# A change to a kernel

A Trainium2 kernel in Tile. Each change is traced through the code before it is run; then its result is given, and at the end why.

## The inputs

From the reference program:

~~~python
D_MODEL = 1024
BATCH = 1
SEQ = 256
DEPTH = 2
CHUNK = 64
Q_BLOCK = 128
ROPE_THETA = 10000.0
RMS_EPS = 1e-6
A_HEADS = D_MODEL // 128
A_HEAD_DIM = 64
D_A = A_HEADS * A_HEAD_DIM
IDX_HEADS = 8
IDX_DIM = 32
TOPK_MAX = 256
B_HEADS = D_MODEL // 256
B_HEAD_DIM = 64
D_B = B_HEADS * 2 * B_HEAD_DIM
D_MIX = D_A + D_B
D_FF = -(-8 * D_MODEL // (3 * 256)) * 256
IN_SPLITS = (D_A, D_A, D_A, IDX_HEADS * IDX_DIM, IDX_DIM, IDX_HEADS, D_B, D_B, D_B)
D_IN = D_A * 3 + IDX_HEADS * IDX_DIM + IDX_DIM + IDX_HEADS + D_B * 3
kernel_name = "hybrid_dsa_diffattn_swiglu_trunk"
_drawn_inputs = setup_inputs
def setup_inputs(seed: int = 0) -> dict:
    key = jax.random.key(seed)
    ks = jax.random.split(key, 14)
    f32 = jnp.float32
    nrm = lambda k, shape, fan_in: jax.random.normal(k, shape, f32) * (fan_in ** -0.5)
    gain = lambda k, shape: 1.0 + 0.02 * jax.random.normal(k, shape, f32)
    return {
        "x": jax.random.normal(ks[0], (BATCH, SEQ, D_MODEL), f32),
        "w_in": nrm(ks[1], (DEPTH, D_MODEL, D_IN), D_MODEL),
        "w_out": nrm(ks[2], (DEPTH, D_MIX, D_MODEL), D_MIX),
        "g_mix": gain(ks[3], (DEPTH, D_MODEL)),
        "lam_q1": 0.1 * jax.random.normal(ks[4], (DEPTH, B_HEAD_DIM), f32),
        "lam_k1": 0.1 * jax.random.normal(ks[5], (DEPTH, B_HEAD_DIM), f32),
        "lam_q2": 0.1 * jax.random.normal(ks[6], (DEPTH, B_HEAD_DIM), f32),
        "lam_k2": 0.1 * jax.random.normal(ks[7], (DEPTH, B_HEAD_DIM), f32),
        "g_subln": gain(ks[8], (DEPTH, 2 * B_HEAD_DIM)),
        "g_ffn": gain(ks[9], (DEPTH, D_MODEL)),
        "w_gate": nrm(ks[10], (DEPTH, D_MODEL, D_FF), D_MODEL),
        "w_up": nrm(ks[11], (DEPTH, D_MODEL, D_FF), D_MODEL),
        "w_down": nrm(ks[12], (DEPTH, D_FF, D_MODEL), D_FF),
        "g_final": gain(ks[13], (D_MODEL,)),
    }
def setup_inputs(seed=0):
    import zlib
    import numpy as np
    out = dict(_drawn_inputs(seed))
    spreads = {}
    factors = {'g_subln': 3.045, 'g_final': 7.645, 'g_ffn': 4.888}
    for name, (base, spread) in spreads.items():
        noise = np.random.default_rng([zlib.crc32(name.encode()), seed]).standard_normal(out[name].shape)
        drawn = base * np.exp(spread * noise) if base else spread * noise
        out[name] = jnp.asarray(drawn.astype(out[name].dtype))
    for name, factor in factors.items():
        out[name] = (out[name] * factor).astype(out[name].dtype)
    return out
~~~

## The kernel

This version passes the check below. Lines that stand in the diff are not repeated here, as marked.

~~~python
# ... lines 1 to 5 stand in the diff
from concourse.masks import make_identity
from concourse._compat import with_exitstack
F32 = mybir.dt.float32
F32R = mybir.dt.float32r
BF16 = mybir.dt.bfloat16
I32 = mybir.dt.int32
# ... lines 12 to 17 stand in the diff
DEPTH = 2
CHUNK = 64
DFF = 2816
KT = D // P
# ... lines 22 to 71 stand in the diff
        src, kts, c0, n = chunks[c]
        t = pool.tile([P, len(kts), n], F32, tag="wraw", bufs=3, name=f"wraw{c}")
        nc.sync.dma_start(t, src[kts[0] * P:(kts[-1] + 1) * P, c0:c0 + n].rearrange("(k p) n -> p k n", p=P))
        raw[c] = t
# ... lines 76 to 82 stand in the diff
            nc.scalar.copy(hi, raw[c][:, s:s + step])
# ... lines 84 to 92 stand in the diff
        while state["split"] <= min(c + ahead_split, len(chunks) - 1):
            split(state["split"])
            state["split"] += 1
    def mm3(ps, act, kt, w, first, last):
        hi, lo = act[kt]
        whi, wlo = w
# ... lines 99 to 134 stand in the diff
        y = small(n, name + "y0")
        nc.vector.tensor_scalar(y.bitcast(I32), v.bitcast(I32), 1, None, op0=ALU.arith_shift_right)
        nc.vector.tensor_scalar(y.bitcast(I32), y.bitcast(I32), -1.0, float(0x5F3759DF), op0=ALU.mult, op1=ALU.add)
        for i in range(3):
            t = small(n, f"{name}t{i}")
            if n == 1:
                nc.vector.tensor_scalar(t, y, y, half, op0=ALU.mult, op1=ALU.mult)
            else:
                nc.vector.tensor_tensor(t, y, y, op=ALU.mult)
                nc.vector.tensor_tensor(t, t, half, op=ALU.mult)
            y2 = small(n, f"{name}y{i + 1}")
# ... lines 146 to 168 stand in the diff
        for h in range(2):
            junk = pool.tile([P, 512], BF16, tag="sqjunk", name=f"sq_{name}{h}")
            nc.scalar.activation(junk, X[b][:, h * 512:(h + 1) * 512], AF.Square, accum_out=ss[:, h:h + 1])
        v = small(1, f"ms_{name}")
# ... lines 173 to 190 stand in the diff
    def rope_evac(ps, r, b, nh, hd, name):
        n = nh * hd
        hh = hd // 2
        t0 = 0 if hd == 64 else 128
        raw_ = pool.tile([P, 512], F32, tag="rp0", bufs=2, name=f"rp0_{name}")
        nc.scalar.activation(raw_[:, :n], ps[:, :n], AF.Copy, scale=r)
        a = pool.tile([P, 512], F32, tag="rp1", bufs=2, name=f"rp1_{name}")
        cosb = rope_sb[:, b, t0:t0 + hd].unsqueeze(1).to_broadcast([P, nh, hd])
        sinb = rope_sb[:, b, t0 + hd:t0 + 2 * hd].rearrange("p (t d) -> p t d", t=2).unsqueeze(1).to_broadcast([P, nh, 2, hh])
        nc.vector.tensor_tensor(a[:, :n].rearrange("p (h d) -> p h d", h=nh),
                                raw_[:, :n].rearrange("p (h d) -> p h d", h=nh), cosb, op=ALU.mult)
        c = pool.tile([P, 512], F32, tag="rp2", bufs=2, name=f"rp2_{name}")
# ... lines 203 to 220 stand in the diff
            nc.scalar.activation(v, ps, AF.Copy, scale=r)
            T[nm, b] = v
# ... lines 223 to 266 stand in the diff
            nc.vector.tensor_tensor_reduce(out=p[:, i, :nk], in0=ps[:, i, :nk], in1=mask[:, :nk], scale=-0.125,
                                           scalar=3.0e38, op0=ALU.add, op1=ALU.min, accum_out=mx[:, i:i + 1])
        for i in range(2):
            nc.scalar.activation(p[:, i, :nk], p[:, i, :nk], AF.Exp, scale=-1.0, bias=mx[:, i:i + 1],
                                 accum_out=sm[:, i:i + 1])
# ... lines 272 to 289 stand in the diff
            nc.vector.tensor_scalar(nl, r1, neglam[:, L:L + 1], None, op0=ALU.mult)
            for i in range(2):
# ... lines 292 to 303 stand in the diff
        nc.vector.tensor_reduce(v, sq, axis=AX.X, op=ALU.add)
        nc.vector.tensor_scalar(v, v, 1.0 / P, EPS, op0=ALU.mult, op1=ALU.add)
# ... lines 306 to 438 stand in the diff
    for dim in (64, 32):
        pos = np.arange(S, dtype=np.float32)
        inv = np.float32(10000.0) ** (-np.arange(0, dim, 2, dtype=np.float32) / np.float32(dim))
        ang = (pos[:, None] * inv[None, :].astype(np.float32)).astype(np.float32)
        c, s = np.cos(ang), np.sin(ang)
        cols += [c, c, -s, s]
    return np.ascontiguousarray(np.concatenate(cols, axis=1).astype(np.float32))
_OUT = ((1, 256, 1024), "float32")
def kernel(x, w_in, w_out, g_mix, lam_q1, lam_k1, lam_q2, lam_k2, g_subln, g_ffn, w_gate, w_up, w_down, g_final):
    import numpy as np
    import concourse.bacc as bacc
    from concourse.bass_utils import run_bass_kernel_spmd
# ... lines 451 to 457 stand in the diff
    arrays, args = {}, []
    for name, a in ins.items():
        a = np.ascontiguousarray(a)
        arrays[f"in_{name}_dram"] = a
        args.append(nc.dram_tensor(f"in_{name}_dram", a.shape, mybir.dt.from_np(a.dtype), kind="ExternalInput").ap())
    args.append(nc.dram_tensor("out_0_dram", _OUT[0], mybir.dt.from_np(np.dtype(_OUT[1])), kind="ExternalOutput").ap())
    with tile.TileContext(nc) as tc:
        tile_hybrid_trunk(tc, *args)
    r = run_bass_kernel_spmd(nc, [arrays], core_ids=[0])
    return r.results[0]["out_0_dram"]
~~~

## The check

Each version is built for the chip and then run in the instruction-level simulator with its race detector on. The run must end, and the outputs must be finite and agree with the reference within bounds. A version can fail by a data race, a semaphore race, a deadlock, NaN or inf, wrong values, a read of memory that it has not written, or a refusal by the build. The simulator fills memory that was never written with NaN and refuses most reads of bytes that still belong to an earlier tile. Tile gives a tile its slot at its first write; tiles of one tag take their slots in the order in which the code first writes them, while other ready work may be reordered; a deadlock over slots is found when the kernel is built.

## Change 1, to the kernel above

~~~diff
--- before.py
+++ after.py
@@ -1,5 +1,4 @@
 import math
-from contextlib import ExitStack
 import concourse.bass as bass
 import concourse.tile as tile
 from concourse import mybir
@@ -12,6 +11,7 @@
 AF = mybir.ActivationFunctionType
 ALU = mybir.AluOpType
 AX = mybir.AxisListType
+ENG = mybir.EngineType
 P = 128
 D = 1024
 S = 256
@@ -22,50 +22,99 @@
 NB = S // P
 COL = {"qa": 0, "ka": 512, "va": 1024, "idx": 1536, "qb": 1832, "kb": 2344, "vb": 2856}
 NCOL = {"qa": 512, "ka": 512, "va": 512, "idx": 296, "qb": 512, "kb": 512, "vb": 512}
+GROUPS = ("idx", "qb", "kb", "vb", "qa", "ka", "va")
 TOPK = 64
 BIG = 1.0e30
 TAKEN = -3.0e38
 EPS = 1e-6
+class Weave:
+    def __init__(self):
+        self.now = 0.0
+        self.ev = {}
+        self.threads = []
+    def spend(self, cost):
+        self.now += cost
+    def done(self, name, delay=0.0):
+        self.ev[name] = self.now + delay
+    def spawn(self, gen):
+        self.threads.append([gen, (self.now, ())])
+    def _ready(self, cond):
+        t, names = cond
+        for n in names:
+            if n not in self.ev:
+                return None
+            t = max(t, self.ev[n])
+        return t
+    def _step(self, gen):
+        try:
+            delay, names = next(gen)
+        except StopIteration:
+            return None
+        return (self.now + delay, names)
+    def run(self, main):
+        cond = (self.now, ())
+        while True:
+            stepped = False
+            for th in self.threads:
+                r = self._ready(th[1])
+                if r is not None and r <= self.now:
+                    th[1] = self._step(th[0])
+                    if th[1] is None:
+                        self.threads.remove(th)
+                    stepped = True
+                    break
+            if stepped:
+                continue
+            r = self._ready(cond) if cond is not None else None
+            if r is not None and r <= self.now:
+                cond = self._step(main)
+                continue
+            if cond is None and not self.threads:
+                return
+            times = [self._ready(th[1]) for th in self.threads] + [r]
+            times = [t for t in times if t is not None]
+            assert times, "nothing can go on"
+            self.now = max(self.now, min(times))
 @with_exitstack
 def tile_hybrid_trunk(ctx, tc, x, w_in, w_out, g_mix, lam, g_subln, g_ffn, w_gate, w_up, w_down,
                       g_final, rope, out):
     nc = tc.nc
     pool = ctx.enter_context(tc.tile_pool(name="pool", bufs=1))
     psum = ctx.enter_context(tc.tile_pool(name="psum", bufs=1, space=bass.MemoryType.PSUM))
-    def acc_bank(name):
-        return psum.tile([P, 512], F32, tag="acc", bufs=4, name=name)
-    def att_bank(name):
-        return psum.tile([P, 512], F32, tag="att", bufs=4, name=name)
+    W = Weave()
+    def bank(name):
+        return psum.tile([P, 512], F32, tag="bank", bufs=8, name=name)
     def small(n, name, dt=F32):
         return pool.tile([P, n], dt, tag=f"small{n}", bufs=24, name=name)
-    X = [pool.tile([P, D], F32, tag=f"x{b}", name=f"x{b}") for b in range(NB)]
-    for h in range(2):
-        nc.sync.dma_start(X[0][:, h * 512:(h + 1) * 512], x[0, 0:P, h * 512:(h + 1) * 512])
-    def load_gain(vec, name):
-        g = pool.tile([P, D], F32, tag="gain", bufs=1, name=name)
-        nc.scalar.dma_start(g, vec.partition_broadcast(P))
-        return g
-    g_next = load_gain(g_mix[0], "gmix0")
-    ident = pool.tile([P, P], F32, tag="ident", name="ident")
-    make_identity(nc, ident)
     NSUB = 1024
     chunks = []
-    def add_chunk(src, kts, c0, nc_):
-        chunks.append((src, kts, c0, nc_))
+    plan = {}
+    def add_chunk(src, kts, c0, n):
+        chunks.append((src, kts, c0, n))
         return len(chunks) - 1
-    class Group:
-        pass
-    plan = {}
     for L in range(DEPTH):
-        for nm in ("idx", "qb", "kb", "vb", "qa", "ka", "va"):
-            plan[L, nm] = [add_chunk(w_in[L], range(k, k + 4), COL[nm], NCOL[nm]) for k in (0, 4)]
-        plan[L, "out"] = [add_chunk(w_out[L], range(k, k + 2), 0, D) for k in (4, 6, 0, 2)]
+        for nm in GROUPS:
+            steps = ((0, 2), (2, 4), (4, 8)) if (L == 0 and nm == "idx") else ((0, 4), (4, 8))
+            for a, e in steps:
+                c = add_chunk(w_in[L], range(a, e), COL[nm], NCOL[nm])
+                for k in range(a, e):
+                    plan[L, nm, k] = c
+        for a in (4, 6, 0, 2):
+            c = add_chunk(w_out[L], range(a, a + 2), 0, D)
+            for k in (a, a + 1):
+                plan[L, "out", k] = c
         for j in range(6):
             n = min(512, DFF - j * 512)
             step = 4 if n == 512 else 8
             for nm, w in (("gate", w_gate), ("up", w_up)):
-                plan[L, nm, j] = [add_chunk(w[L], range(k, k + step), j * 512, n) for k in range(0, KT, step)]
-        plan[L, "down"] = [add_chunk(w_down[L], range(k, k + 2), 0, D) for k in range(0, DFF // P, 2)]
+                for a in range(0, KT, step):
+                    c = add_chunk(w[L], range(a, a + step), j * 512, n)
+                    for k in range(a, a + step):
+                        plan[L, nm, j, k] = c
+        for a in range(0, DFF // P, 2):
+            c = add_chunk(w_down[L], range(a, a + 2), 0, D)
+            for k in (a, a + 1):
+                plan[L, "down", k] = c
     raw = {}
     parts = {}
     def load(c):
@@ -76,7 +125,6 @@
     def split(c):
         src, kts, c0, n = chunks[c]
         step = max(1, NSUB // n) if n != 296 else 2
-        subs = []
         for s in range(0, len(kts), step):
             hi = pool.tile([P, step, n], F32R, tag="whi", bufs=6, name=f"whi{c}_{s}")
             lo = pool.tile([P, step, n], F32R, tag="wlo", bufs=6, name=f"wlo{c}_{s}")
@@ -84,9 +132,8 @@
             nc.vector.tensor_tensor(lo, raw[c][:, s:s + step], hi.bitcast(F32), op=ALU.subtract)
             for i in range(step):
                 parts[c, kts[s + i]] = (hi[:, i], lo[:, i])
-            subs.append((hi, lo))
     state = {"load": 0, "split": 0}
-    def ensure(c, ahead_load, ahead_split):
+    def ensure(c, ahead_load=3, ahead_split=1):
         while state["load"] <= min(c + ahead_load, len(chunks) - 1):
             load(state["load"])
             state["load"] += 1
@@ -99,36 +146,63 @@
         nc.tensor.matmul(ps, hi, whi, start=first, stop=False)
         nc.tensor.matmul(ps, hi, wlo, start=False, stop=False)
         nc.tensor.matmul(ps, lo, whi, start=False, stop=last)
+        W.spend(3 * max(0.107, 0.216 * ps.shape[-1] / 512))
+    def transpose(o, i):
+        nc.tensor.transpose(o, i, ident)
+        W.spend(0.107)
+    ROWS = 2 * DEPTH * KT + DEPTH + 2 * DEPTH
+    rows = pool.tile([ROWS, P], F32, tag="rows", name="rows")
+    X = [pool.tile([P, D], F32, tag=f"x{b}", name=f"x{b}") for b in range(NB)]
+    nc.sync.dma_start(X[0], x[0, 0:P, :])
+    nc.scalar.dma_start(rows[0:DEPTH * KT], g_mix.rearrange("l (k p) -> (l k) p", p=P))
+    nc.scalar.dma_start(rows[DEPTH * KT:2 * DEPTH * KT], g_ffn.rearrange("l (k p) -> (l k) p", p=P))
+    c0 = 2 * DEPTH * KT
+    nc.scalar.dma_start(rows[c0:c0 + DEPTH], g_subln)
+    nc.scalar.dma_start(rows[c0 + DEPTH:ROWS], lam.rearrange("l a d -> (l a) d"))
+    ensure(0, 1, -1)
+    nc.sync.dma_start(X[1], x[0, P:2 * P, :])
+    ensure(0, 2, -1)
     rope_sb = pool.tile([P, NB, 192], F32, tag="rope", name="rope_sb")
-    lam_sb = pool.tile([P, DEPTH, 4, 64], F32, tag="lamv", name="lam_sb")
-    gsub_sb = pool.tile([P, DEPTH], F32, tag="gsub", name="gsub_sb")
+    nc.sync.dma_start(rope_sb, rope.rearrange("(b p) c -> p b c", p=P))
+    warm = pool.tile([P, 512], BF16, tag="warm", name="warm")
+    nc.vector.memset(warm, 0.0)
+    ident = pool.tile([P, P], F32, tag="ident", name="ident")
+    make_identity(nc, ident)
+    ones = pool.tile([P, P], F32, tag="ones", name="ones")
+    nc.gpsimd.memset(ones, 1.0)
     smask = pool.tile([P, NB, S], F32, tag="smask", name="smask")
+    nc.gpsimd.memset(smask, 0.0)
+    for b in range(NB):
+        nc.gpsimd.memset(smask[0:CHUNK, b, (2 * b + 1) * CHUNK:], -BIG)
+        if (2 * b + 2) * CHUNK < S:
+            nc.gpsimd.memset(smask[CHUNK:, b, (2 * b + 2) * CHUNK:], -BIG)
+    gT = pool.tile([P, ROWS], F32, tag="gT", name="gT")
     neglam = pool.tile([P, DEPTH], F32, tag="neglam", name="neglam")
-    def early_loads():
-        nc.scalar.dma_start(rope_sb, rope.rearrange("(b p) c -> p b c", p=P))
-        nc.sync.dma_start(X[1], x[0, P:2 * P, :])
-        nc.gpsimd.dma_start(lam_sb.rearrange("p a b c -> p (a b c)"),
-                            lam.rearrange("a b c -> (a b c)").partition_broadcast(P))
-        for L in range(DEPTH):
-            nc.gpsimd.dma_start(gsub_sb[:, L:L + 1], g_subln[L].rearrange("(p o) -> p o", o=1))
-    def constants():
-        nc.gpsimd.memset(smask, 0.0)
-        for b in range(NB):
-            nc.gpsimd.memset(smask[0:CHUNK, b, (2 * b + 1) * CHUNK:], -BIG)
-            if (2 * b + 2) * CHUNK < S:
-                nc.gpsimd.memset(smask[CHUNK:, b, (2 * b + 2) * CHUNK:], -BIG)
+    def gcol(kind, L, k=0):
+        c = {"mix": L * KT + k, "ffn": DEPTH * KT + L * KT + k, "sub": 2 * DEPTH * KT + L}[kind]
+        return gT[:, c:c + 1]
+    def gain_columns():
+        wm = bank("warmup")
+        for i in range(10):
+            nc.tensor.matmul(wm, warm[:, :P], warm, start=True, stop=True)
+        pg = bank("gT")
+        nc.tensor.transpose(pg[:, :ROWS], rows, ident[:ROWS, :ROWS])
+        nc.vector.tensor_copy(gT, pg[:, :ROWS])
+    def lambdas():
+        lv = gT[:, c0 + DEPTH:ROWS].rearrange("p (l a) -> p l a", a=2)
+        pr = small(2, "lamprod")
+        nc.vector.tensor_tensor(pr, lv[:, :, 0], lv[:, :, 1], op=ALU.mult)
+        pl = bank("lam")
+        for i in range(2):
+            nc.tensor.matmul(pl[:, 2 * i:2 * i + 2], ones[64 * i:64 * i + 64, :], pr[64 * i:64 * i + 64, :],
+                             start=True, stop=True)
+        e = small(4, "lamexp")
+        nc.scalar.activation(e, pl[:, :4], AF.Exp)
         for L in range(DEPTH):
             lam_init = 0.8 - 0.6 * math.exp(-0.3 * L)
-            d = small(2, f"lamdot{L}")
-            junk = pool.tile([P, 64], F32, tag="lamjunk", name=f"lamjunk{L}")
-            for i in range(2):
-                nc.vector.scalar_tensor_tensor(junk, lam_sb[:, L, 2 * i], 1.0, lam_sb[:, L, 2 * i + 1],
-                                               op0=ALU.mult, op1=ALU.mult, accum_out=d[:, i:i + 1])
-            e = small(2, f"lamexp{L}")
-            nc.scalar.activation(e, d, AF.Exp)
-            nc.vector.scalar_tensor_tensor(neglam[:, L:L + 1], e[:, 1:2], -lam_init, e[:, 0:1],
+            nc.vector.scalar_tensor_tensor(neglam[:, L:L + 1], e[:, 2 + L:3 + L], -lam_init, e[:, L:L + 1],
                                            op0=ALU.add, op1=ALU.subtract)
-            nc.vector.tensor_scalar(gsub_sb[:, L:L + 1], gsub_sb[:, L:L + 1], 1.0 - lam_init, None, op0=ALU.mult)
+            nc.vector.tensor_scalar(gcol("sub", L), gcol("sub", L), 1.0 - lam_init, None, op0=ALU.mult)
     def rsqrt(v, n, name):
         half = small(n, name + "h")
         nc.vector.tensor_scalar(half, v, 0.5, None, op0=ALU.mult)
@@ -146,23 +220,22 @@
             nc.vector.scalar_tensor_tensor(y2, t, 1.5, y, op0=ALU.subtract, op1=ALU.mult, reverse0=True)
             y = y2
         return y
-    def transpose_split(src, name, scale=None):
-        n = src.shape[1] // P
-        pt = att_bank(f"pt_{name}").rearrange("p (k t) -> p k t", k=4)
-        for k in range(n):
-            nc.tensor.transpose(pt[:, k], src[:, k * P:(k + 1) * P], ident)
-        return split_psum(pt[:, :n], name, scale=scale)
-    def split_psum(pt, name, scale=None, tag="act", bufs=16):
+    def split_psum(pt, name, scales=None, tag="act", bufs=12):
         n = pt.shape[1]
         hi = pool.tile([P, 4, P], F32R, tag=tag if isinstance(tag, str) else tag[0], bufs=bufs, name=f"hi_{name}")
         lo = pool.tile([P, 4, P], F32R, tag=tag if isinstance(tag, str) else tag[1], bufs=bufs, name=f"lo_{name}")
-        if scale is None:
+        if scales is None:
             nc.scalar.copy(hi[:, :n], pt)
             nc.vector.tensor_tensor(lo[:, :n], pt, hi[:, :n].bitcast(F32), op=ALU.subtract)
+        elif len(scales) == 1:
+            nc.scalar.activation(hi[:, :n], pt, AF.Copy, scale=scales[0])
+            nc.vector.scalar_tensor_tensor(lo[:, :n], pt, scales[0], hi[:, :n].bitcast(F32),
+                                           op0=ALU.mult, op1=ALU.subtract)
         else:
-            nc.scalar.activation(hi[:, :n], pt, AF.Copy, scale=scale)
-            nc.vector.scalar_tensor_tensor(lo[:, :n], pt, scale, hi[:, :n].bitcast(F32),
-                                           op0=ALU.mult, op1=ALU.subtract)
+            for k in range(n):
+                nc.scalar.activation(hi[:, k], pt[:, k], AF.Copy, scale=scales[k])
+                nc.vector.scalar_tensor_tensor(lo[:, k], pt[:, k], scales[k], hi[:, k].bitcast(F32),
+                                               op0=ALU.mult, op1=ALU.subtract)
         return [(hi[:, k], lo[:, k]) for k in range(n)]
     def norm_rstd(b, name):
         ss = small(2, f"ss_{name}")
@@ -173,18 +246,24 @@
         nc.vector.tensor_tensor(v, ss[:, 0:1], ss[:, 1:2], op=ALU.add)
         nc.vector.tensor_scalar(v, v, 1.0 / D, EPS, op0=ALU.mult, op1=ALU.add)
         return rsqrt(v, 1, f"rs_{name}")
-    def norm_T(b, g, name):
-        act = []
+    acts = {}
+    rstd = {}
+    def norm(kind, L, b, wait):
+        key = (kind, L, b)
+        acts[key] = []
         for h in range(2):
-            xg = pool.tile([P, 512], F32, tag="xg", bufs=2, name=f"xg_{name}{h}")
-            nc.vector.tensor_tensor(xg, X[b][:, h * 512:(h + 1) * 512], g[:, h * 512:(h + 1) * 512], op=ALU.mult)
-            act += transpose_split(xg, f"{name}{h}")
-        return act
+            yield wait[h], ()
+            pt = bank(f"pt_{kind}{L}{b}{h}").rearrange("p (k t) -> p k t", k=4)
+            for k in range(4):
+                transpose(pt[:, k], X[b][:, (4 * h + k) * P:(4 * h + k + 1) * P])
+            acts[key] += split_psum(pt, f"{kind}{L}{b}{h}", scales=[gcol(kind, L, 4 * h + k) for k in range(4)])
+            W.done(("act",) + key + (h,), 1.3)
+        rstd[key] = norm_rstd(b, f"{kind}{L}{b}")
     T = {}
     def matT(t, n, name, tag):
-        pt = att_bank(f"ptq_{name}").rearrange("p (k t) -> p k t", k=4)
+        pt = bank(f"ptq_{name}").rearrange("p (k t) -> p k t", k=4)
         for k in range(n):
-            nc.tensor.transpose(pt[:, k], t[:, k * P:(k + 1) * P], ident)
+            transpose(pt[:, k], t[:, k * P:(k + 1) * P])
         o = pool.tile([P, 4, P], F32, tag=tag, bufs=2, name=f"T_{name}")
         nc.scalar.copy(o[:, :n], pt[:, :n])
         return o
@@ -203,18 +282,20 @@
         nc.vector.tensor_tensor(c[:, :n].rearrange("p (h t d) -> p h t d", h=nh, t=2),
                                 raw_[:, :n].rearrange("p (h t d) -> p h t d", h=nh, t=2)[:, :, ::-1, :], sinb, op=ALU.mult)
         return a, c
-    def proj(L, nm, b, act, r, ps):
+    def after_proj(L, nm, b, ps):
         name = f"{nm}{L}{b}"
+        r = rstd["mix", L, b]
         if nm == "idx":
             w = small(8, f"iw{L}{b}")
             nc.vector.tensor_scalar(w, ps[:, 288:296], r, 8 ** -0.5, op0=ALU.mult, op1=ALU.mult)
             T["iw", b] = w
             a, c = rope_evac(ps, r, b, 9, 32, name)
-            t = pool.tile([P, 384], F32, tag="xg", bufs=2, name=f"ixt{L}{b}")
+            t = pool.tile([P, 384], F32, tag="hff", bufs=2, name=f"ixt{L}{b}")
             nc.vector.tensor_tensor(t[:, :256], a[:, :256], c[:, :256], op=ALU.add)
             nc.vector.tensor_tensor(t[:, 256:].rearrange("p (r d) -> p r d", r=4),
                                     a[:, 256:288].unsqueeze(1).to_broadcast([P, 4, 32]),
                                     c[:, 256:288].unsqueeze(1).to_broadcast([P, 4, 32]), op=ALU.add)
+            yield 5.0, ()
             T["ix", b] = matT(t, 3, name, "ixT")
         elif nm in ("va", "vb"):
             v = pool.tile([P, 512], F32, tag=nm, bufs=2, name=name)
@@ -223,44 +304,53 @@
         else:
             a, c = rope_evac(ps, r, b, 8, 64, name)
             nc.vector.tensor_tensor(a, a, c, op=ALU.add)
+            yield 5.0, ()
             T[nm, b] = matT(a, 4, name, nm + "T")
-    def indexer(L, b):
-        nk = (b + 1) * P
-        sc = pool.tile([P, S], F32, tag="score", bufs=2, name=f"score{L}{b}")
-        first = True
-        for g in range(4):
-            ps = att_bank(f"dots{L}{b}{g}").rearrange("p (i k) -> p i k", i=2)
-            for i in range(2):
-                for kt in range(b + 1):
-                    nc.tensor.matmul(ps[:, i, kt * P:(kt + 1) * P], T["ix", b][32 * g:32 * g + 32, i, :],
-                                     T["ix", kt][32 * g:32 * g + 32, 2, :], start=True, stop=True)
-            rl = pool.tile([P, 2, S], F32, tag="relu", bufs=2, name=f"relu{L}{b}{g}")
-            nc.scalar.activation(rl[:, :, :nk], ps[:, :, :nk], AF.Relu, scale=32 ** -0.5)
-            for i in range(2):
-                h = g + 4 * i
-                nc.vector.scalar_tensor_tensor(sc[:, :nk], rl[:, i, :nk], T["iw", b][:, h:h + 1],
-                                               smask[:, b, :nk] if first else sc[:, :nk],
-                                               op0=ALU.mult, op1=ALU.add)
-                first = False
-        cur = sc
-        for it in range(TOPK // 8):
-            m8 = small(8, f"m8_{L}{b}{it}")
-            nc.vector.max(m8, cur[:, :nk])
-            nxt = pool.tile([P, S], F32, tag="topk", bufs=3, name=f"topk{L}{b}{it}")
-            nc.vector.match_replace(out=nxt[:, :nk], in_to_replace=m8, in_values=cur[:, :nk], imm_value=TAKEN)
-            cur = nxt
-        m = pool.tile([P, S], F32, tag="amask", bufs=2, name=f"amask{L}{b}")
-        nc.vector.tensor_scalar(m[:, :nk], cur[:, :nk], 0.5 * TAKEN, -BIG, op0=ALU.is_gt, op1=ALU.mult)
-        T["mask", b] = m
+        W.done((nm, L, b), 1.0 if nm[0] != "v" else 1.5)
+    def small_mm(cost, *a, **k):
+        nc.tensor.matmul(*a, **k)
+        W.spend(cost)
+    def indexer(L):
+        for b in range(NB):
+            yield 0, tuple(("idx", L, i) for i in range(b + 1))
+            nk = (b + 1) * P
+            sc = pool.tile([P, S], F32, tag="score", bufs=2, name=f"score{L}{b}")
+            first = True
+            for g in range(4):
+                if g:
+                    yield 1.0, ()
+                ps = bank(f"dots{L}{b}{g}").rearrange("p (i k) -> p i k", i=2)
+                for i in range(2):
+                    for kt in range(b + 1):
+                        small_mm(0.213, ps[:, i, kt * P:(kt + 1) * P], T["ix", b][32 * g:32 * g + 32, i, :],
+                                 T["ix", kt][32 * g:32 * g + 32, 2, :], start=True, stop=True)
+                rl = pool.tile([P, 2, S], F32, tag="relu", bufs=2, name=f"relu{L}{b}{g}")
+                nc.scalar.activation(rl[:, :, :nk], ps[:, :, :nk], AF.Relu, scale=32 ** -0.5)
+                for i in range(2):
+                    h = g + 4 * i
+                    nc.vector.scalar_tensor_tensor(sc[:, :nk], rl[:, i, :nk], T["iw", b][:, h:h + 1],
+                                                   smask[:, b, :nk] if first else sc[:, :nk],
+                                                   op0=ALU.mult, op1=ALU.add)
+                    first = False
+            cur = sc
+            for it in range(TOPK // 8):
+                m8 = small(8, f"m8_{L}{b}{it}")
+                nc.vector.max(m8, cur[:, :nk])
+                nxt = pool.tile([P, S], F32, tag="topk", bufs=3, name=f"topk{L}{b}{it}")
+                nc.vector.match_replace(out=nxt[:, :nk], in_to_replace=m8, in_values=cur[:, :nk], imm_value=TAKEN)
+                cur = nxt
+            m = pool.tile([P, S], F32, tag="amask", bufs=2, name=f"amask{L}{b}")
+            nc.vector.tensor_scalar(m[:, :nk], cur[:, :nk], 0.5 * TAKEN, -BIG, op0=ALU.is_gt, op1=ALU.mult)
+            T["mask", b] = m
     def softmax_pair(L, b, q, k, mask, pair, name):
         nk = (b + 1) * P
-        ps = att_bank(f"lg_{name}").rearrange("p (i k) -> p i k", i=2)
+        ps = bank(f"lg_{name}").rearrange("p (i k) -> p i k", i=2)
         for i, h in enumerate(pair):
-            rows = slice(64 * (h % 2), 64 * (h % 2) + 64)
+            rws = slice(64 * (h % 2), 64 * (h % 2) + 64)
             for kt in range(b + 1):
-                nc.tensor.matmul(ps[:, i, kt * P:(kt + 1) * P], T[q, b][rows, h // 2, :], T[k, kt][rows, h // 2, :],
-                                 start=True, stop=True)
-        p = pool.tile([P, 2, S], F32, tag="prob", bufs=4, name=f"p_{name}")
+                small_mm(0.213, ps[:, i, kt * P:(kt + 1) * P], T[q, b][rws, h // 2, :], T[k, kt][rws, h // 2, :],
+                         start=True, stop=True)
+        p = pool.tile([P, 2, S], F32, tag="prob", bufs=5, name=f"p_{name}")
         mx = small(2, f"mx_{name}")
         sm = small(2, f"sm_{name}")
         for i in range(2):
@@ -272,18 +362,21 @@
         rc = small(2, f"rc_{name}")
         nc.vector.reciprocal(rc, sm)
         return p, rc
-    def probT(p, b, name):
-        pt = att_bank(f"ppt_{name}").rearrange("p (i t q) -> p i t q", i=2, t=2)
-        o = pool.tile([P, 2, 2, P], F32, tag="probT", bufs=3, name=f"pT_{name}")
+    def probT(p, b, name, tag, bufs):
+        pt = bank(f"ppt_{name}").rearrange("p (i t q) -> p i t q", i=2, t=2)
+        o = pool.tile([P, 2, b + 1 if tag != "probT" else 2, P], F32, tag=tag, bufs=bufs, name=f"pT_{name}")
         for i in range(2):
             for kt in range(b + 1):
-                nc.tensor.transpose(pt[:, i, kt], p[:, i, kt * P:(kt + 1) * P], ident)
+                transpose(pt[:, i, kt], p[:, i, kt * P:(kt + 1) * P])
         nc.scalar.copy(o[:, :, :b + 1], pt[:, :, :b + 1])
         return o
-    def attn_b(L, b):
-        nk = (b + 1) * P
-        ob = att_bank(f"ob{L}{b}").rearrange("p (h d) -> p h d", h=4)
-        for hp in range(2):
+    def attn_b(L):
+        items = [(b, hp) for b in range(NB) for hp in range(2)]
+        ready = {}
+        prob = {}
+        obank = {}
+        def qk(b, hp):
+            nk = (b + 1) * P
             p0, r0 = softmax_pair(L, b, "qb", "kb", smask[:, b], (4 * hp, 4 * hp + 2), f"b{L}{b}{hp}0")
             p1, r1 = softmax_pair(L, b, "qb", "kb", smask[:, b], (4 * hp + 1, 4 * hp + 3), f"b{L}{b}{hp}1")
             nl = small(2, f"nl{L}{b}{hp}")
@@ -292,12 +385,29 @@
                 nc.vector.tensor_scalar(p1[:, i, :nk], p1[:, i, :nk], nl[:, i:i + 1], None, op0=ALU.mult)
                 nc.vector.scalar_tensor_tensor(p0[:, i, :nk], p0[:, i, :nk], r0[:, i:i + 1], p1[:, i, :nk],
                                                op0=ALU.mult, op1=ALU.add)
-            pT = probT(p0, b, f"b{L}{b}{hp}")
+            prob[b, hp] = p0
+            ready[b, hp] = W.now + (5.0 if b == 0 else 6.5)
+        yield 0, tuple((m, L, 0) for m in ("qb", "kb"))
+        qk(*items[0])
+        for n, (b, hp) in enumerate(items):
+            if n + 1 < len(items):
+                nb = items[n + 1][0]
+                yield 2.5, tuple((m, L, i) for m in ("qb", "kb") for i in range(nb + 1))
+                qk(*items[n + 1])
+            yield max(0.0, ready[b, hp] - W.now), ()
+            pT = probT(prob[b, hp], b, f"b{L}{b}{hp}", "probT", 2)
+            yield 1.3, tuple(("vb", L, i) for i in range(b + 1))
+            if hp == 0:
+                obank[b] = bank(f"ob{L}{b}").rearrange("p (h d) -> p h d", h=4)
+            ob = obank[b]
             for i in range(2):
                 h = 2 * hp + i
                 for kt in range(b + 1):
-                    nc.tensor.matmul(ob[:, h, :], pT[:, i, kt], T["vb", kt][:, h * P:(h + 1) * P],
-                                     start=(kt == 0), stop=(kt == b))
+                    small_mm(0.213, ob[:, h, :], pT[:, i, kt], T["vb", kt][:, h * P:(h + 1) * P],
+                             start=(kt == 0), stop=(kt == b))
+            if hp == 1:
+                W.spawn(subln(L, b, ob))
+    def subln(L, b, ob):
         sq = pool.tile([P, 4, P], F32, tag="silu", bufs=2, name=f"osq{L}{b}")
         nc.scalar.activation(sq, ob, AF.Square)
         v = small(4, f"ov{L}{b}")
@@ -306,133 +416,154 @@
         rs = rsqrt(v, 4, f"or{L}{b}")
         on = pool.tile([P, 4, P], F32, tag="hff", bufs=2, name=f"on{L}{b}")
         nc.vector.tensor_tensor(on, ob, rs.unsqueeze(2).to_broadcast([P, 4, P]), op=ALU.mult)
-        T["mixb", b] = transpose_split(on.rearrange("p h d -> p (h d)"), f"mb{L}{b}", scale=gsub_sb[:, L:L + 1])
-    def attn_a1(L, b):
-        nk = (b + 1) * P
-        res = []
-        for n, pair in enumerate(((0, 2), (1, 3), (4, 6), (5, 7))):
-            p, rc = softmax_pair(L, b, "qa", "ka", T["mask", b], pair, f"a{L}{b}{n}")
+        yield 5.0, ()
+        pt = bank(f"pt_mb{L}{b}").rearrange("p (k t) -> p k t", k=4)
+        for k in range(4):
+            transpose(pt[:, k], on[:, k])
+        T["mixb", b] = split_psum(pt, f"mb{L}{b}", scales=[gcol("sub", L)])
+        W.done(("mixb", L, b), 1.8)
+    PAIRS = ((0, 2), (1, 3), (4, 6), (5, 7))
+    def attn_a(L):
+        items = [(b, n) for b in range(NB) for n in range(4)]
+        ready, prob, pTs = {}, {}, {}
+        def qk(b, n):
+            nk = (b + 1) * P
+            p, rc = softmax_pair(L, b, "qa", "ka", T["mask", b], PAIRS[n], f"a{L}{b}{n}")
             for i in range(2):
                 nc.vector.tensor_scalar(p[:, i, :nk], p[:, i, :nk], rc[:, i:i + 1], None, op0=ALU.mult)
-            pT = probT(p, b, f"a{L}{b}{n}")
-            res.append((pair, pT))
-        return res
-    def attn_a2(L, b, res):
-        po = att_bank(f"po{L}{b}").rearrange("p (h q) -> p h q", h=4)
-        for pair, pT in res:
+            prob[b, n] = p
+            ready[b, n] = W.now + (3.2 if b == 0 else 4.2)
+        AHEAD = 2
+        nq = 0
+        for n, (b, pr) in enumerate(items):
+            while nq < min(n + AHEAD + 1, len(items)):
+                yield (0.8 if nq else 0.0), tuple((m, L, i) for m in ("qa", "ka") for i in range(items[nq][0] + 1))
+                qk(*items[nq])
+                nq += 1
+            yield max(0.0, ready[b, pr] - W.now), ()
+            pTs[b, pr] = probT(prob[b, pr], b, f"a{L}{b}{pr}", f"pT{b}", 4)
+            if pr == 3:
+                W.done(("pta", L, b), 1.2)
+                W.spawn(pv_a(L, b, [pTs[b, i] for i in range(4)]))
+    def pv_a(L, b, pTs):
+        yield 0, (("pta", L, b),) + tuple(("va", L, i) for i in range(b + 1))
+        po = bank(f"po{L}{b}").rearrange("p (h q) -> p h q", h=4)
+        for pair, pT in zip(PAIRS, pTs):
             for i, h in enumerate(pair):
                 for kt in range(b + 1):
-                    nc.tensor.matmul(po[64 * (h % 2):64 * (h % 2) + 64, h // 2, :], T["va", kt][:, h * 64:(h + 1) * 64],
-                                     pT[:, i, kt], start=(kt == 0), stop=(kt == b))
+                    small_mm(0.213, po[64 * (h % 2):64 * (h % 2) + 64, h // 2, :], T["va", kt][:, h * 64:(h + 1) * 64],
+                             pT[:, i, kt], start=(kt == 0), stop=(kt == b))
         T["mixa", b] = split_psum(po, f"ma{L}{b}")
-    ensure(1, 0, -1)
-    early_loads()
-    for L in range(DEPTH):
-        g = g_next
-        acts, rs = [None] * NB, [None] * NB
-        def head(b):
-            acts[b] = norm_T(b, g, f"n{L}{b}")
-            rs[b] = norm_rstd(b, f"n{L}{b}")
-        def group(nm):
-            ch = plan[L, nm]
-            ensure(ch[-1], 3, 1)
-            for b in range(NB):
-                ps = acc_bank(f"ps_{nm}{L}{b}")
-                for kt in range(KT):
-                    mm3(ps[:, :NCOL[nm]], acts[b], kt, parts[ch[kt // 4], kt], kt == 0, kt == KT - 1)
-                proj(L, nm, b, acts[b], rs[b], ps)
-        for b in range(NB):
-            head(b)
-        g = g_next = load_gain(g_ffn[L], f"gffn{L}")
-        group("idx")
-        if L == 0:
-            constants()
-        group("qb")
-        for b in range(NB):
-            indexer(L, b)
-        group("kb")
-        group("vb")
-        for b in range(NB):
-            attn_b(L, b)
-        group("qa")
-        group("ka")
-        group("va")
-        for b in range(NB):
-            res = attn_a1(L, b)
-            attn_a2(L, b, res)
-        wo = plan[L, "out"]
-        ensure(wo[-1], 3, 1)
-        po = [[acc_bank(f"wo{L}{b}{h}") for h in range(2)] for b in range(NB)]
-        for half, base in ((0, 4), (1, 0)):
-            for b in range(NB):
-                act = T["mixb", b] if base == 4 else T["mixa", b]
-                for k in range(4):
-                    w = parts[wo[2 * half + k // 2], base + k]
+        W.done(("mixa", L, b), 1.8)
+    ffT = {}
+    FT = [("rp0", "rp1"), ("rp2", "relu"), ("prob", "prob"), ("qbT", "kbT"), ("vb", "qaT"), ("kaT", "va")]
+    def after_up(L, j, b, n, s, ps):
+        hh = pool.tile([P, 512], F32, tag="hff", bufs=2, name=f"hff{L}{j}{b}")
+        nc.vector.scalar_tensor_tensor(hh[:, :n], ps[:, :n], rstd["ffn", L, b], s[:, :n], op0=ALU.mult, op1=ALU.mult)
+        yield 2.5, ()
+        pt = bank(f"pth{L}{j}{b}").rearrange("p (k t) -> p k t", k=4)
+        for k in range(n // P):
+            transpose(pt[:, k], hh[:, k * P:(k + 1) * P])
+        t = split_psum(pt[:, :n // P], f"ff{L}{j}{b}", tag=FT[j], bufs=5 if FT[j][0] == "prob" else 2)
+        for i, e in enumerate(t):
+            ffT[L, b, 4 * j + i] = e
+        W.done(("ff", L, j, b), 1.8)
+    def group(kind, L, key, n, first, after):
+        banks = [bank(f"ps_{key[1]}{L}{key[2] if len(key) > 2 else ''}{b}") for b in range(NB)]
+        halves = (0, 1)
+        order = [(b, h) for b in range(NB) for h in halves] if first else [(b, h) for h in halves for b in range(NB)]
+        for b, h in order:
+            for k in range(4 * h, 4 * h + 4):
+                c = plan[key + (k,)]
+                ensure(c)
+                yield 0, (("act", kind, L, b, h),)
+                mm3(banks[b][:, :n], acts[kind, L, b], k, parts[c, k], k == 0, k == KT - 1)
+            if h == 1:
+                after(b, banks[b])
+    def main():
+        for L in range(DEPTH):
+            for nm in GROUPS:
+                if L == 0 and nm == "qb":
+                    lambdas()
+                yield from group("mix", L, (L, nm), NCOL[nm], nm == "idx",
+                                 lambda b, ps, nm=nm: W.spawn(after_proj(L, nm, b, ps)))
+                if nm == "idx":
+                    W.spawn(indexer(L))
+                elif nm == "kb":
+                    W.spawn(attn_b(L))
+                elif nm == "ka":
+                    W.spawn(attn_a(L))
+            po = [[bank(f"wo{L}{b}{h}") for h in range(2)] for b in range(NB)]
+            for mx, base in (("mixb", 4), ("mixa", 0)):
+                for b in range(NB):
+                    for k in range(4):
+                        c = plan[L, "out", base + k]
+                        ensure(c)
+                        yield 0, ((mx, L, b),)
+                        w = parts[c, base + k]
+                        for h in range(2):
+                            sl = slice(h * 512, (h + 1) * 512)
+                            mm3(po[b][h], T[mx, b], k, (w[0][:, sl], w[1][:, sl]), base == 4 and k == 0,
+                                base == 0 and k == 3)
+                    if base == 0:
+                        for h in range(2):
+                            sl = slice(h * 512, (h + 1) * 512)
+                            nc.vector.tensor_tensor(X[b][:, sl], po[b][h], X[b][:, sl], op=ALU.add)
+                        W.spawn(norm("ffn", L, b, (1.0, 0.6)))
+            for j in range(6):
+                n = min(512, DFF - j * 512)
+                silus = {}
+                def after_gate(b, ps):
+                    s = pool.tile([P, 512], F32, tag="silu", bufs=2, name=f"silu{L}{j}{b}")
+                    nc.scalar.activation(s[:, :n], ps[:, :n], AF.Silu, scale=rstd["ffn", L, b])
+                    silus[b] = s
+                yield from group("ffn", L, (L, "gate", j), n, j == 0, after_gate)
+                yield from group("ffn", L, (L, "up", j), n, False,
+                                 lambda b, ps: W.spawn(after_up(L, j, b, n, silus[b], ps)))
+            nk = DFF // P
+            pd = [[bank(f"dn{L}{b}{h}") for h in range(2)] for b in range(NB)]
+            def down(b, h, kt):
+                w = parts[plan[L, "down", kt], kt]
+                sl = slice(h * 512, (h + 1) * 512)
+                mm3(pd[b][h], ffT, (L, b, kt), (w[0][:, sl], w[1][:, sl]), kt == 0, kt == nk - 1)
+            TAIL = 6
+            for kt in range(nk - TAIL):
+                ensure(plan[L, "down", kt], 3, 2)
+                for b in range(NB):
+                    yield 0, (("ff", L, kt // 4, b),)
                     for h in range(2):
-                        sl = slice(h * 512, (h + 1) * 512)
-                        mm3(po[b][h], act, k, (w[0][:, sl], w[1][:, sl]), half == 0 and k == 0, half == 1 and k == 3)
-        h2, r2 = [None] * NB, [None] * NB
-        for b in range(NB):
-            for h in range(2):
-                sl = slice(h * 512, (h + 1) * 512)
-                nc.vector.tensor_tensor(X[b][:, sl], po[b][h], X[b][:, sl], op=ALU.add)
-            h2[b] = norm_T(b, g, f"f{L}{b}")
-            r2[b] = norm_rstd(b, f"f{L}{b}")
-        g_next = load_gain(g_mix[L + 1] if L + 1 < DEPTH else g_final, f"gnext{L}")
-        ffT = [[], []]
-        FT = [("rp0", "rp1"), ("rp2", "relu"), ("prob", "prob"), ("qbT", "kbT"), ("vb", "qaT"), ("kaT", "va")]
-        for j in range(6):
-            n = min(512, DFF - j * 512)
-            pg = {}
-            for nm in ("gate", "up"):
-                ch = plan[L, nm, j]
-                ensure(ch[-1], 3, 1)
-                per = KT // len(ch)
-                for b in range(NB):
-                    ps = acc_bank(f"ps_{nm}{L}{j}{b}")
-                    for kt in range(KT):
-                        mm3(ps[:, :n], h2[b], kt, parts[ch[kt // per], kt], kt == 0, kt == KT - 1)
-                    if nm == "gate":
-                        s = pool.tile([P, 512], F32, tag="silu", bufs=2, name=f"silu{L}{j}{b}")
-                        nc.scalar.activation(s[:, :n], ps[:, :n], AF.Silu, scale=r2[b])
-                        pg[b] = s
-                    else:
-                        hh = pool.tile([P, 512], F32, tag="hff", bufs=2, name=f"hff{L}{j}{b}")
-                        nc.vector.scalar_tensor_tensor(hh[:, :n], ps[:, :n], r2[b], pg[b][:, :n],
-                                                       op0=ALU.mult, op1=ALU.mult)
-                        pt = att_bank(f"pth{L}{j}{b}").rearrange("p (k t) -> p k t", k=4)
-                        for k in range(n // P):
-                            nc.tensor.transpose(pt[:, k], hh[:, k * P:(k + 1) * P], ident)
-                        bufs = {"prob": 4}.get(FT[j][0], 2)
-                        ffT[b] += split_psum(pt[:, :n // P], f"ff{L}{j}{b}", tag=FT[j], bufs=bufs)
-        dn = plan[L, "down"]
-        nk = DFF // P
-        pd = [[acc_bank(f"dn{L}{b}{h}") for h in range(2)] for b in range(NB)]
-        def down(b, h, kt):
-            w = parts[dn[kt // 2], kt]
-            sl = slice(h * 512, (h + 1) * 512)
-            mm3(pd[b][h], ffT[b], kt, (w[0][:, sl], w[1][:, sl]), kt == 0, kt == nk - 1)
-        TAIL = 6
-        for kt in range(nk - TAIL):
-            if kt % 2 == 0:
-                ensure(dn[kt // 2], 3, 2)
+                        down(b, h, kt)
+            ensure(plan[L, "down", nk - 1], 3, 1)
             for b in range(NB):
                 for h in range(2):
-                    down(b, h, kt)
-        ensure(dn[-1], 3, 1)
-        for b in range(NB):
-            for h in range(2):
-                for kt in range(nk - TAIL, nk):
-                    down(b, h, kt)
-                sl = slice(h * 512, (h + 1) * 512)
-                nc.vector.tensor_tensor(X[b][:, sl], pd[b][h], X[b][:, sl], op=ALU.add)
-    for b in range(NB):
+                    for kt in range(nk - TAIL, nk):
+                        yield 0, (("ff", L, kt // 4, b),)
+                        down(b, h, kt)
+                    sl = slice(h * 512, (h + 1) * 512)
+                    nc.vector.tensor_tensor(X[b][:, sl], pd[b][h], X[b][:, sl], op=ALU.add)
+                    if L + 1 == DEPTH:
+                        final(b, h)
+                if L + 1 < DEPTH:
+                    W.spawn(norm("mix", L + 1, b, (1.0, 0.6)))
+    gfin = {}
+    fin = {}
+    def final(b, h):
+        if "g" not in gfin:
+            gfin["g"] = pool.tile([P, D], F32, tag="wraw", bufs=3, name="gfin")
+            nc.scalar.dma_start(gfin["g"], g_final.partition_broadcast(P))
+        if h == 0:
+            return
         r = norm_rstd(b, f"fin{b}")
         for h in range(2):
             sl = slice(h * 512, (h + 1) * 512)
-            o = pool.tile([P, 512], F32, tag="xg", bufs=2, name=f"fo{b}{h}")
-            nc.vector.scalar_tensor_tensor(o, X[b][:, sl], r, g_next[:, sl], op0=ALU.mult, op1=ALU.mult)
+            o = pool.tile([P, 512], F32, tag="hff", bufs=2, name=f"fo{b}{h}")
+            nc.vector.scalar_tensor_tensor(o, X[b][:, sl], r, gfin["g"][:, sl], op0=ALU.mult, op1=ALU.mult)
             nc.sync.dma_start(out[0, b * P:(b + 1) * P, sl], o)
+    with tc.manual_schedule(engines={ENG.PE}):
+        gain_columns()
+        for b in range(NB):
+            W.spawn(norm("mix", 0, b, (0.0, 0.0)))
+        W.run(main())
 def _rope_tables():
     import numpy as np
     cols = []
@@ -451,7 +582,7 @@
     nc = bacc.Bacc("TRN2", target_bir_lowering=False, num_devices=1)
     ins = {
         "x": x, "w_in": w_in, "w_out": w_out, "g_mix": g_mix,
-        "lam": np.stack([lam_q1, lam_k1, lam_q2, lam_k2], axis=1),
+        "lam": np.stack([np.concatenate([lam_q1, lam_q2], axis=1), np.concatenate([lam_k1, lam_k2], axis=1)], axis=1),
         "g_subln": g_subln, "g_ffn": g_ffn, "w_gate": w_gate, "w_up": w_up, "w_down": w_down,
         "g_final": g_final, "rope": _rope_tables(),
     }
~~~

### Trace

1. Hunks in order.
- Imports: `ExitStack` dropped, `ENG` added.
- `Weave`: a build-time interleaver of generators. PSUM tags `acc`/`att` (4+4) merge into `bank`, `bufs=8`. `plan` is now indexed per k.
- `ensure` gets defaults (3, 1) and is called per k.
- New tiles `rows` [38,128], `gT`, `warm`, `ones`. `lambdas` uses two matmuls into bank `lam`.
- `split_psum`: per-k scales, `act` bufs 16 to 12. `norm` transposes `X` directly.
- `after_proj`, `indexer`, `attn_b`, `subln`, `attn_a`, `pv_a` become generators. `ixt` and `fo` move to tag `hff`; `prob` has 5 slots, `probT` 2, new `pT0`/`pT1` 4.
- `main`, `group`, `final`, all inside `tc.manual_schedule(engines={ENG.PE})`.
- Host `lam` is re-laid as [2,2,128].

2. Gains. `ROWS` = 32+2+4 = 38. Rows 0:16 take `g_mix`, 16:32 `g_ffn`, 32:34 `g_subln`, 34:38 `lam`, so every row is written before `transpose(pg[:, :ROWS], rows, ident[:ROWS, :ROWS])`. `gcol("mix", L, k)` is column L·8+k, whose partition p holds g[L, k·128+p], the feature on partition p of the transposed `X`. The indices agree.

3. Lambda values. Rows 34..37 are (L0 q1|q2), (L0 k1|k2), (L1 q), (L1 k). `pr[p, l]` is q·k, with partitions 0:64 for pair 1 and 64:128 for pair 2. `pl[:, 0:2]` holds dot1 for L0, L1, and `pl[:, 2:4]` dot2. `neglam` = (e[2+L] − lam_init) − e[L], the same formula as before. Groups are single matmuls, so the second `start=True` clears bits only and the data in columns 0:2 stays.

4. Lambda bank: can the two writes overlap?
- i=0: `matmul(pl[:, 0:2], ones[0:64, :], pr[0:64, :])`, operands start at partition 0, K=64.
- i=1: `matmul(pl[:, 2:4], ones[64:128, :], pr[64:128, :])`, operands start at partition 64.
- The Trainium skill, "TensorE: Matmul & The Clock Gate", says the row tile position follows the start partition of `lhsT`/`rhs`, and that matmuls in distinct row groups run concurrently, starting a few ns apart. So these are row tiles (0,0) and (64,0).
- Both outputs span all 128 partitions (`ones` has 128 columns) of the one tile `pl = bank("lam")`: one bank, all four quadrants.
- The Trainium skill, "PSUM — Partial Sum Buffer", says different row tiles may not access one bank at the same time, that software must synchronise them, and that with 1-2 columns the sums come out silently wrong. Each output here has 2 columns.
- What lies between them? They are adjacent in the loop, with no PE instruction in between. The columns are disjoint, and no third engine reads between them. Tile gives two TensorE instructions queue order only, which does not suffice across row tiles; the safe form is one PSUM tile per row tile.
- The rest of the kernel is built around this rule: `PAIRS = ((0, 2), (1, 3), ...)` and `(4 * hp, 4 * hp + 2)` keep one parity of h, so one row tile, per `lg_` bank; `dots{L}{b}{g}` is one bank per 32-row group g. `po` in `pv_a` differs by output partitions (column tiles), which is allowed. `lam` alone puts two row tiles into one bank.
- No printed line orders the two writes. This is a bank conflict, issued at L=0 before group `qb`, on every schedule.

5. `T["mask", b]` at build time. `indexer` raises no event and `attn_a` waits on `qa`/`ka` only. Estimated clock: `idx` costs 48·0.125 ≈ 6, each 512-wide group 48·0.216 ≈ 10.4. The indexer needs the `idx` events (delay 5+1) and 3 delays of 1.0 per b, so it ends about 15 after spawn, inside `qb`/`kb`. `attn_a` is spawned five groups after `idx`. Both masks of the current layer are in `T` by then.

6. Weight slots, `whi` 6. A 512-wide chunk of 4 k gives 2 tiles. In a non-first group the order is (b0,h0),(b1,h0),(b0,h1),(b1,h1): at chunk c, chunks c and c+1 are split, 4 tiles, plus c−1 whose matmuls are already written. For `gate` j=0 (`first`): at (b0,h1) chunks c0, c1, c2 are split, 6 tiles, and (b1,h0) reuses c0. Exactly 6. `out`: 2 tiles a chunk; at `mixb` b0 k=2, chunks o0, o1, o2 = 6; at `mixa` b0 k=2, o2, o3 and gate c0 = 6. Down tail: kt=15 is chunk 7, splits to 9; then `ensure(chunk 10, 3, 1)` splits 10 and 11. The tail reads chunks 8, 9, 10 = 6 tiles, and for L=0 chunk 11 (next `idx`, 2 tiles) waits for chunk 8, released after the last (b1,h1) tail. `split(11)` is written before the tail; its ScalarE and VectorE work waits, while the banks `pd[b][h]` are separate tiles, so PE proceeds without them, provided `ffT` tiles exist. j=5 splits into tags `kaT`/`va` are written after yield 2.5 and come before kt=15. No cycle found.

7. PSUM slots, 8 in one tag. In the `out` phase: 4 `wo` banks are held until the `mixa` half. `attn_a` uses transient `lg`/`ppt` banks, `pv_a` one `po`, `subln` one. The transient `lg` banks are released by VectorE reads that need `prob` slots: AHEAD=2 gives 3 live `p`, against 5. In `attn_b`: `ob` lives across two hp trips, with 2 group banks and 2 `lg`, 1 `ppt`: 6 to 7. With PE order fixed by `manual_schedule`, a deadlock is possible but no ninth live bank is traced. The semantics of `manual_schedule` are not printed.

8. `act`, 12 slots. Norm holds 2 b × 2 h × 2 = 8 until `va` ends; `mixb` takes 4 more, total 12. `mixa` b0 needs 2: its `split_psum` follows the `va` event, and b0's h=0 tiles are released once `va` (b0,h0) completes. `norm("ffn", L, 0)` needs 4 while `mixa` b1 is live; the `mixb` and mix tiles are free by then. It fits.

9. `hff`, 2 slots: `ixt` b0, b1, then `on`, then `hh`, `fo`. Each is read by transposes after a 5.0 or 2.5 delay, and the next pair comes a group later. `FT` tag `prob` holds 4 of 5 for j=2. `after_up` takes `j`, `n`, `silus[b]` as arguments evaluated at spawn, so no late binding occurs. `gfin` on `wraw` comes after all loads and splits.

10. Space: `act` saves 8 KiB, `gain` 4, `xg` 4, `lamv` 2, `probT` 2; `pT0` adds 4, `pT1` 8, `prob` 2, `warm`/`ones`/`rows`/`gT` about 2.2. The net is below zero.

11. Weighing. Step 4 is certain on every schedule and early: two row tiles write bank `lam` back to back with nothing ordering them. A slot deadlock (step 7) or a build refusal of `manual_schedule` would come earlier, but is only possible. The forecast is that the race detector reports a PSUM bank conflict in `lambdas`.

Verdict before the run: it fails with a data race (chance of passing: 17 in 100).

### Result

The version failed with a data race.

~~~text
PsumBankConflict: PSUM bank conflict (core 0): PE WRITE(lam_313) and the earlier PE WRITE(lam_313) both use PSUM bank 0, partitions 0-31, and nothing orders them: the earlier instruction is PE instruction #86 and engine PE is only synchronized with PE instructions through #37. PSUM collision: two Tensor Engine matmuls from different row tiles (stationary operands at SBUF partitions 0 and 64, tiling mode 64x128) write the same PSUM bank quadrant (partitions 0-127 and 0-127) without ordering. The PE array runs different row tiles of one tiling mode concurrently; on trn2 this is NRT error 1004 (PSUM_COLLISION) at 4 or more fp32 columns per matmul and silently wrong sums at 1-2 columns.
Prior Instruction I-314 :  PE Matmult out=[dt.float32@lam_313_set:[[512, 128], [1, 2]]] in=[dt.float32@lamprod_311_set:[[2, 64], [1, 2]], dt.float32@ones_85_set:[[128, 64], [1, 128]]] start_tensor_calc=True stop_tensor_calc=True tile_size=(64, 128) tile_position=(0, 0) 
Current Instruction I-315 :  PE Matmult out=[dt.float32@lam_313_set+2:[[512, 128], [1, 2]]] in=[dt.float32@lamprod_311_set+128:[[2, 64], [1, 2]], dt.float32@ones_85_set+8192:[[128, 64], [1, 128]]] start_tensor_calc=True stop_tensor_calc=True tile_size=(64, 128) tile_position=(64, 0)  update:S[PE_49]+=14
~~~

## Trying a fix

Step 4 found it: `lam_313` is `pl`, I-314 and I-315 its two matmuls, at row tiles (0, 0) and (64, 0), two columns each. The repair has to give each row tile its own bank; the other printed banks hold one row tile.

~~~diff
--- before.py
+++ after.py
@@ -193,10 +193,10 @@
         pr = small(2, "lamprod")
         nc.vector.tensor_tensor(pr, lv[:, :, 0], lv[:, :, 1], op=ALU.mult)
-        pl = bank("lam")
+        e = small(4, "lamexp")
         for i in range(2):
-            nc.tensor.matmul(pl[:, 2 * i:2 * i + 2], ones[64 * i:64 * i + 64, :], pr[64 * i:64 * i + 64, :],
+            pl = bank(f"lam{i}")
+            nc.tensor.matmul(pl[:, :2], ones[64 * i:64 * i + 64, :], pr[64 * i:64 * i + 64, :],
                              start=True, stop=True)
-        e = small(4, "lamexp")
-        nc.scalar.activation(e, pl[:, :4], AF.Exp)
+            nc.scalar.activation(e[:, 2 * i:2 * i + 2], pl[:, :2], AF.Exp)
         for L in range(DEPTH):
             lam_init = 0.8 - 0.6 * math.exp(-0.3 * L)
~~~

Two live tiles of tag `bank` cannot share a bank, so the row tiles no longer meet, and `e` keeps its column layout. One more of the 8 slots is taken briefly, freed by its own `Exp`; SBUF is unchanged. The build already passed, so a slot deadlock is unlikely. The main risk is a later fault hidden by this early stop, since most of the new schedule had not been checked. Chance of passing: 77 in 100.

The patched version passed the check.

The run confirms, in the simulator and not on a chip, that separate banks remove the conflict and that the forecast's later fault did not show. The patch cures the fault and adds no needless order: the two matmuls may still overlap. It gives up the single `Exp` over four columns for two, and takes one more bank for a short while. No other printed place needs the same mend. A bank for each row tile was not the only repair, as the try has it: a wait that holds the second matmul until the first has completed would also have met the rule.

## Why change 1 failed

The rule that decides: matmuls from different row tiles of one tiling mode may not write one bank and quadrant unless software orders them; queue order and disjoint columns do not help. The Trainium skill, "PSUM — Partial Sum Buffer", gives it. Before the change, `scalar_tensor_tensor` formed the lambda dot products on VectorE from `lam_sb`, so no matmul took part.

The fault would reach a chip: at 1-2 columns the sums are silently wrong, and these sums feed `neglam`.

The trace in hindsight. Step 4 decided it, with the cause that the message names.

Step 9 has one false detail: it lists `fo` among the `hff` tiles and says that each is read by transposes after a delay, but `fo` is read by `nc.sync.dma_start(out[0, b * P:(b + 1) * P, sl], o)`, with no transpose and no delay. The verdict does not rest on it.

Step 7 rested on the unprinted meaning of `manual_schedule`, step 5 on an estimated clock. The patched version differs from the failing one only in `lambdas` and passed, so the doubts over a slot deadlock, a build refusal, the mask timing and space are settled for the simulator.

To carry over. When a change adds matmuls of one tiling mode whose operands start at different partitions (0 and 64 here), check whether their outputs share quadrants of one PSUM bank; disjoint columns and queue order do not separate such row tiles, so give each its own PSUM tile or make the later matmul wait until the earlier one has completed.
